# A change to a kernel

A Trainium2 kernel in raw Bass. Each change is traced through the code before it is run; then its result is given, and at the end why.

## The inputs

From the reference program:

~~~python
D_MODEL = 1024
BATCH = 1
SEQ = 512
DEPTH = 1
CHUNK = 64
EPS = 1e-6
D_MIX = D_MODEL
D_A = D_MIX // 2
A_HEADS = 4
A_HEAD_DIM = D_A // A_HEADS
GMLP_BLOCK = 128
D_B = D_MIX - D_A
B_HEADS = 4
B_KEY_DIM = D_B // B_HEADS
B_VAL_DIM = D_B // B_HEADS
D_BK = B_HEADS * B_KEY_DIM
D_BV = B_HEADS * B_VAL_DIM
D_IN = 2 * D_A + 2 * D_BK + 2 * D_BV
N_GROUPS = 4
EXPERTS_PER_GROUP = 8
N_EXPERTS = N_GROUPS * EXPERTS_PER_GROUP
TOP_K_IN_GROUP = 2
D_EXPERT = D_MODEL // 2
MOE_BLOCK = 256
DEPTH_2 = 2
N_MIXERS = 4
CONV_WIDTH = 3
CONV_DIM = D_MODEL
DIL_WINDOWS = (128, 512, 2048)
DIL_RATES = (1, 4, 16)
DIL_HEADS = 8
DIL_HEAD_DIM = D_MODEL // DIL_HEADS
DIL_DIM = DIL_HEADS * DIL_HEAD_DIM
SWA_HALF = 128
SWA_Q_HEADS = 16
SWA_KV_HEADS = 4
SWA_HEAD_DIM = 64
SWA_DIM = SWA_Q_HEADS * SWA_HEAD_DIM
DIFF_HEADS = 8
DIFF_HEAD_DIM = D_MODEL // (2 * DIFF_HEADS)
DIFF_DIM = DIFF_HEADS * 2 * DIFF_HEAD_DIM
Q_BLOCK = 128
ROPE_THETA = 10000.0
NORM_EPS = 1e-6
SUBLN_EPS = 1e-5
def setup_inputs(seed=0):
    out = dict(first_inputs(seed))
    for name, value in second_inputs(seed + 1).items():
        if name != "x":
            out[name + "_2"] = value
    return out
def setup_inputs(seed=0):
    import zlib
    import numpy as np
    out = dict(_drawn_inputs(seed))
    spreads = {}
    factors = {'gmlp_v_gain': 2.936,
     'hgrn_lower_bounds': 4.022,
     'b_group_router': 6.424,
     'b_expert_router': 3.454,
     'norm_g_2': 5.666,
     'final_g_2': 2.822}
    for name, (base, spread) in spreads.items():
        noise = np.random.default_rng([zlib.crc32(name.encode()), seed]).standard_normal(out[name].shape)
        drawn = base * np.exp(spread * noise) if base else spread * noise
        out[name] = __import__('jax').numpy.asarray(drawn.astype(out[name].dtype))
    for name, factor in factors.items():
        out[name] = (out[name] * factor).astype(out[name].dtype)
    return out
~~~

## The kernel

This version passes the check below. Parts that the changes do not touch are left out, as marked.

~~~python
from contextlib import ExitStack
import numpy as np
import concourse.bass as bass
from concourse import mybir
F32 = mybir.dt.float32
F32R = mybir.dt.float32r
BF = mybir.dt.bfloat16
I32 = mybir.dt.int32
ALU = mybir.AluOpType
ACT = mybir.ActivationFunctionType
AX = mybir.AxisListType
D = 1024
NE = 32
CAP = 64
NOV = 12
NSLOT = (2 * NE + NOV) * CAP
# ... lines 17 to 23 stand in the diff
hi lo wdone tok turn nh nl tta ttd
lb q fsig f lf k scm b t e qe ke kd dec qb g i
kt_pe kt sc_pe sce scm_po st sta ot obe vvt uev hv ho gm_pe ga
cs md hres mp mpd
rt_pe rt_act lt mb ctl ovx wts12 gexp pc rx
wm0 wm1 wm2 wm3 wn0 wn1
# ... lines 30 to 36 stand in the diff
FEAT = {*range(0, 2), *range(P_C0, P_CO), P_DIL, *range(P_V + 2, P_DO)}
ORDER = {6: (2, 3, 0, 1), 7: (2, 3, 0, 1)}
def cno(i, n):
    return 4 * i + n if i < P_MOE else 33 + 4 * (i - P_C0) + n
C_WR = 32
def done(c):
    return c + 1 if c < C_WR else c
def program(nc, A, out):
    ctx = ExitStack()
    with ctx:
        def sb(name, shape, dt=F32):
            return ctx.enter_context(nc.sbuf_tensor(name, shape, dt))
        S = {n: ctx.enter_context(nc.semaphore("s_" + n)) for n in SEMS}
        s_rows = [ctx.enter_context(nc.semaphore(f"s_rows{p}")) for p in range(4)]
        s_un = [ctx.enter_context(nc.semaphore(f"s_un{p}")) for p in range(4)]
# ... lines 52 to 55 left out
        hres = same.enter_context(nc.sbuf_tensor("hres", [128, 4, D], F32))
        same.close()
        xlo = sb("xlo", [128, 4, D], F32R)
        cols = sb("cols", [128, N_COLS])
        ident = sb("ident", [128, 128])
        ones = sb("ones", [128, 128])
        sm = sb("sm", [128, 64])
        gate = sb("gate", [128, 2, D])
        mcol = sb("mcol", [128, 2, 2, 8])
        AR = 17152
        ar = same.enter_context(nc.sbuf_tensor("ar", [128, AR], F32))
# ... lines 67 to 74 left out
        def operands(name):
            return [top.enter_context(nc.sbuf_tensor(name + n, shape, F32R)) for n, shape in (
# ... lines 77 to 82 left out
        op_b = operands("b_")
        ps = ctx.enter_context(nc.psum_tensor("ps", [128, 8, 512], F32))
        y_d = nc.dram_tensor("y_scratch", [NSLOT, D], F32, kind="Internal").ap()
        def area(off, *shape):
            n = int(np.prod(shape))
            assert off + n <= AR, (off, shape)
            v = ar[:, off:off + n]
            if len(shape) == 2:
                v = v.rearrange("p (a b) -> p a b", a=shape[0])
            if len(shape) == 3:
                v = v.rearrange("p (a b c) -> p a b c", a=shape[0], b=shape[1])
            return v
        def f32(ap):
            return ap.bitcast(F32)
        def row(off, n):
            return A["rows"][:, off:off + n].partition_broadcast(128)
# ... lines 99 to 145 left out
        rs, rs2 = sm[:, 0:4], sm[:, 4:8]
# ... lines 147 to 177 left out
        ctl = rt[:, 32:64].bitcast(I32)
        ov = [area(4096, 4096), area(0, 4096)]
        xTg = [area(13056 + 2048 * j, 8, 256) for j in range(2)]
        i256 = w_flat[:, 0:256]
        OHr, fac = area(8192, 4, 256), area(9216, 256)
        sg, hh, hT = area(9472, 256), area(9728, 256), area(9984, 2, 128)
        xg3, xT3, OH3 = area(10240, 512), area(10752, 8, 64), area(11264, 4, 64)
        sg3, hh3, hT3, ysb3 = xg3[:, 0:256], xg3[:, 256:512], area(11264, 2, 128), area(10752, 512)
# ... lines 186 to 192 stand in the diff
        zz = [area(15368, 512), area(15880, 512)]
        qkd = [area(3072 * j, 6, 512) for j in range(2)]
        zT = [area(6144 + 512 * j, 512) for j in range(2)]
        vall = ring[:, free_ring[1], :].rearrange("p (t e) -> p t e", t=4)
        mask = area(8192, 1152)
        Sb = [area(9344 + 768 * j, 768) for j in range(2)]
        PT = area(10880, 512)
        sw = [area(11392 + 512 * j, 512) for j in range(2)]
        yTd = area(12416, 8, 512)
        x0d = area(0, 4, D)
        tmpd = [area(4096, 512), area(4608, 512)]
        cosT, sinT = gate[:, 0, 0:512], gate[:, 0, 512:1024]
# ... lines 205 to 211 stand in the diff
        TILES = [(h, r) for h in range(8) for r in range(7) if h < 6 or r < 6] + [(6, 6), (7, 6)]
        PROJ = (0, 1, 5)
        def tile_panel(g):
# ... lines 215 to 230 left out
        def tensor_program(pe):
            def mm(o, l, m, start, stop):
                return pe.matmul(o, l, m, start=start, stop=stop, skip_group_check=True)
            def turn(x, un, banks):
                for p in range(4):
                    pe.wait_ge(s_un[p], un)
                    for k in range(8):
                        t = pe.transpose(ps[:, banks[k], p * 128:(p + 1) * 128], x[:, p, k * 128:(k + 1) * 128],
                                         ident[:, :])
                        if p == 3:
                            t.then_inc(S["turn"], 1)
            def lead_panel(i, ops, nb, banks):
                NH, NL, WH, WL = ops
# ... lines 244 to 260 left out
            def feature_tiles(i, ops, banks, js, bank_free):
                NH, NL, WH, WL = ops
# ... lines 263 to 277 left out
            def token_panel(i, ops, b, nb=None):
                NH, NL, WH, WL = ops
                bank = b if isinstance(b, tuple) else (b, b + 1, b + 2, b + 3)
                for n, ch in enumerate(ORDER.get(i, (0, 1, 2, 3))):
# ... lines 282 to 284 left out
                    if n == 3:
# ... lines 286 to 288 left out
                        for t in range(4):
                            for kk in range(2):
                                k, o = 2 * ch + kk, ps[:, bank[t], :]
                                nh, nl = (a[:, k, t * 128:(t + 1) * 128] for a in (NH, NL))
# ... lines 293 to 389 left out
            for m, k in enumerate((4, 5, 6, 7, 0, 1, 2, 3)):
# ... lines 391 to 394 left out
                src = U_ if k < 4 else OB
# ... lines 396 to 412 left out
            NH, NL, WH, WL = op_a
# ... lines 414 to 451 left out
            def pick_third(b):
                for p in range(4):
                    for m, v in enumerate((f32(xhi[:, p, :]), f32(xlo[:, p, :]))):
                        first, end = p + m == 0, p + m == 4
                        mm(ps[0:64, b, :], OH3[:, p, :], v[:, 0:512], first, end)
                        t = mm(ps[64:128, b, :], OH3[:, p, :], v[:, 512:1024], first, end)
                return t
            def turn_third(b):
                for j in range(4):
                    t = pe.transpose(ps[:, b, j * 128:(j + 1) * 128], xg3[:, j * 128:(j + 1) * 128], ident[:, :])
                return t
            def up(x, b, pan):
                for k in range(8):
                    for j in range(2):
                        t = mm(ps[64 * j:64 * j + 64, b, :], x[:, k, :], pan[j][:, k * 512:(k + 1) * 512],
                               k == 0, k == 7)
                return t
            def turn_h(h, b):
                for c in range(2):
                    t = pe.transpose(ps[:, b, c * 128:(c + 1) * 128], h[:, c * 128:(c + 1) * 128], ident[:, :])
                return t
            def down(h, b, pan):
                for q in range(4):
                    for j in range(2):
                        t = mm(ps[64 * j:64 * j + 64, b, :], h[:, q % 2, (q // 2) * 64:(q // 2) * 64 + 64],
                               pan[:, q * 1024 + j * 512:q * 1024 + j * 512 + 512], q == 0, q == 3)
                return t
# ... lines 479 to 496 left out
            n_over, third = read_ctl(pe)
            for n in range(NE):
# ... lines 499 to 530 left out
                if n + 4 < NE:
                    if n % 4 == 0:
                        pe.wait_ge(S["m_fac"], g + 2)
                        pe.wait_ge(S["m_rs"], g + 1)
                        factors(7).then_inc(S["m_row"], 1)
                    pe.wait_ge(S["m_oh"], g + 2)
                    pe.wait_ge(S["m_xt"], 4 + n)
                    pe.wait_ge(S["t_xg"], n + 1)
                    pick(n % 4, 3, (xhi, xlo)).then_inc(S["m_gx"], 1)
                pe.wait_ge(S["m_hh"], n + 1)
                if n:
# ... lines 542 to 568 stand in the diff
                        pe.wait_ge(S["cv"], j + 1)
                def free_x(j, c=c):
                    if c:
                        pe.wait_ge(S["zc"], j + 1)
                def free_b(j, c=c):
                    pe.wait_ge(S["cc"], 4 * c + j + 1)
                def free_z(j, c=c):
                    pe.wait_ge(S["xr"], 4 * c + j + 1)
                i = P_C0 + 4 * c
                if c == 0:
                    lead_panel(i, op_b, N_CV, (0, 1, 2, 3))
# ... lines 580 to 674 left out
        def banks_of(tb):
            return (3, 4, 5, 6, 7, 0, 1, 2) if tb == T_RT else range(8)
        def read_ctl(e):
            n_over = e.value_load(ctl[0:1, 0:1], min_val=0, max_val=NOV)
            bits = [e.value_load(ctl[0:1, 28 + j:29 + j], min_val=0, max_val=65535) for j in range(2)]
            return n_over, lambda n: (bits[n // 16] & (1 << (n % 16))) > 0
        def scalar_program(act):
# ... lines 682 to 700 left out
            def unit(x, ub, ready):
                def squares(p):
                    ready(p)
                    act.activation(x[:, p, :], hres[:, p, :], ACT.Square,
                                   accum_out=rs[:, p:p + 1]).then_inc(s_un[p], 1)
# ... lines 706 to 719 left out
            def turned(ops, gain, natural, tb):
                for k in range(8):
                    nh, src = ops[0][:, k, :], ps[:, banks_of(tb)[k], :]
                    act.wait_ge(S["turn"], tb + k + 1)
                    if natural:
                        nh, src = nh.rearrange("d (i p) -> d p i", p=4), src.rearrange("d (p i) -> d p i", p=4)
# ... lines 726 to 746 stand in the diff
            act.dma_start(cols[:, :], A["cols"]).then_inc(S["cols"], 16)
            act.dma_start(wsT[:, :, :], A["ws"]).then_inc(S["ws"], 16)
            unit(xs, U_IN, lambda p: act.wait_ge(s_rows[p], 16))
            hi(0, 0)
            hi(0, 1)
            act.wait_ge(S["cols"], 16)
            turned(op_a, cols[:, C_G1:C_G1 + 8], True, T_IN)
            act.dma_start(vg, row(R_VG, 512)).then_inc(S["ws"], 16)
            act.wait_ge(S["lb"], 3)
            act.activation(sm[:, 20:28], sm[:, 20:28], ACT.Exp).then_inc(S["lb"], 1)
# ... lines 757 to 866 left out
            def third_block(u):
                act.wait_ge(S["t_gx"], u + 1)
                act.activation(xg3, ps[:, 3, :], ACT.Copy).then_inc(S["t_xg"], 1)
                act.wait_ge(S["t_up"], u + 1)
                silu_gate(sg3, 0).then_inc(S["t_sg"], 1)
                act.wait_ge(S["t_d1"], u + 1)
                copy_h(hT3, 6).then_inc(S["t_ht"], 1)
                act.wait_ge(S["t_d2"], u + 1)
                act.activation(ysb3, ps[:, 1, :], ACT.Copy).then_inc(S["t_y"], 1)
            act.wait_ge(S["ctl"], 1)
            n_over, third = read_ctl(act)
            for n in range(NE):
# ... lines 879 to 887 left out
                with act.Else():
                    if n:
                        for v in ("t_xg", "t_sg", "t_ht", "t_y"):
                            act.wait_ge(S[v], n)
                        act.wait_ge(S["ty"], 32 * n)
                    for v in ("t_xg", "t_sg", "t_ht", "t_y"):
                        act.sem_inc(S[v], 1)
                    act.sem_inc(S["ty"], 32)
                if n:
                    result(n - 1)
                if n % 4 == 0 and n + 4 < NE:
                    act.wait_ge(S["m_row"], g + 2)
                    act.wait_ge(S["m_xt"], 4 + n)
                    act.activation(fac, ps[:, 7, 0:256], ACT.Copy).then_inc(S["m_rs"], 1)
# ... lines 902 to 946 stand in the diff
                    for j in range(4):
                        if i + q == P_C0:
# ... lines 949 to 954 left out
                        if q == 0:
                            if c:
                                act.wait_ge(S["xr"], j + 1)
                            evict(i, j, Cc[:, j, :], ACT.Copy, "cc", j)
                        if q == 3:
# ... lines 960 to 962 left out
                            evict(i + 3, j, zz[j % 2], ACT.Silu, "zc", 4 + j)
            def store_turned(y_t, yb):
                for k in range(8):
                    act.wait_ge(S["y"], yb + k + 1)
                    act.activation(op_b[0][:, k, :], y_t[:, k, :], ACT.Copy).then_inc(S["nh"], 1)
# ... lines 968 to 971 left out
                    next_hi(i, n)
            hi(P_DIL, 1)
# ... lines 974 to 980 stand in the diff
                w, o = sw[m % 2], ps[:, PROJ[g % 3], :]
                act.wait_ge(*tile_done(tile_panel(g), g % 4))
                if m >= 2:
                    act.wait_ge(S["qk"], m - 1)
                act.activation(w[0:64, :], o[64:128, :], ACT.Copy)
                act.activation(w[64:128, :], o[0:64, :], ACT.Copy).then_inc(S["sw"], 1)
# ... lines 987 to 991 left out
            def exp_scores(h, p):
                a, k = 4 * h + p, st[p % 2]
                act.wait_ge(S["att"], 9 * a + 4)
                act.activation(Sb[p % 2], Sb[p % 2], ACT.Exp, bias=k[:, 1:2], scale=scale,
                               accum_out=k[:, 2:3]).then_inc(S["att"], 1)
# ... lines 997 to 1037 left out
            for p in range(4):
                if p != 3:
                    act.wait_ge(S["hres"], 20 + p + 1)
                    act.activation(res[:, p, :], hres[:, p, :], ACT.Square,
                                   accum_out=rs[:, p:p + 1]).then_inc(s_un[p], 1)
                act.wait_ge(s_un[p], U_END + 2)
                act.activation(rs[:, p:p + 1], rs[:, p:p + 1], ACT.Sqrt).then_inc(s_un[p], 1)
        def vector_program(dve):
            def lo(i, n):
                c = C_WR if n is None else cno(i, n)
                feat = n is None or i in FEAT
                ops = op_a if c <= C_WR else op_b
# ... lines 1050 to 1057 left out
            def mean_square(p, a, ub):
                dve.wait_ge(s_un[p], ub + 1)
                dve.tensor_scalar(a[:, p:p + 1], a[:, p:p + 1], 1.0 / D, EPS, ALU.mult, ALU.add).then_inc(s_un[p], 1)
            def inverse(p, a, ub):
                dve.wait_ge(s_un[p], ub + 3)
                dve.reciprocal(a[:, p:p + 1], a[:, p:p + 1]).then_inc(s_un[p], 1)
# ... lines 1064 to 1066 left out
            def unit(x, ub, ready):
# ... lines 1068 to 1082 left out
                inverse(3, rs, ub)
                scaled(3)
            def turned(ops, gain, natural, tb, nb):
                for k in range(8):
                    nh, nl, src = ops[0][:, k, :], ops[1][:, k, :], ps[:, banks_of(tb)[k], :]
                    if natural:
                        nh, nl = nh.rearrange("d (i p) -> d p i", p=4), nl.rearrange("d (i p) -> d p i", p=4)
                        src = src.rearrange("d (p i) -> d p i", p=4)
                    dve.wait_ge(S["nh"], nb + k + 1)
                    dve.scalar_tensor_tensor(out=nl, in0=src, scalar=gain[:, k:k + 1], in1=f32(nh), op0=ALU.mult,
# ... lines 1093 to 1112 stand in the diff
            lo(0, 1)
            dve.wait_ge(S["cols"], 16)
            turned(op_a, cols[:, C_G1:C_G1 + 8], True, T_IN, N_IN)
            l0, l1 = cols[:, C_LB:C_LB + 4], cols[:, C_LB + 4:C_LB + 8]
# ... lines 1117 to 1123 left out
            dve.reciprocal(e1, e1).then_inc(S["lb"], 1)
# ... lines 1125 to 1260 left out
            for m, k in enumerate((4, 5, 6, 7, 0, 1, 2, 3)):
                gain = 1.0 if k < 4 else cols[:, C_OG + k - 4:C_OG + k - 3]
                dve.wait_ge(S["nh"], N_MIX + m + 1)
                dve.scalar_tensor_tensor(out=op_a[1][:, k, :].rearrange("d (p i) -> d i p", p=4),
                                         in0=ps[:, m, :].rearrange("d (i p) -> d i p", p=4), scalar=gain,
                                         in1=f32(op_a[0][:, k, :].rearrange("d (p i) -> d i p", p=4)), op0=ALU.mult,
                                         op1=ALU.subtract).then_inc(S["nl"], 1)
            def mod_end(l):
                dve.wait_ge(S["mp"], 3 * l + 1)
                dve.tensor_tensor(mcol[:, l, 1, :], ps[:, 0, 0:8], cols[:, C_BM + 16 * l:C_BM + 16 * l + 8],
                                  ALU.add).then_inc(S["mpd"], 1)
                dve.tensor_tensor(mcol[:, l, 0, :], ps[:, 0, 8:16], cols[:, C_BM + 16 * l + 8:C_BM + 16 * l + 16],
                                  ALU.add).then_inc(S["mpd"], 1)
                dve.wait_ge(S["mpd"], 5 * l + 2)
# ... lines 1275 to 1280 stand in the diff
                    g = gate[:, l, 512 * c:512 * c + 512]
                    dve.tensor_tensor(g, ps[:, (1, 2 if l else 6)[c], :], g, ALU.add).then_inc(S["mpd"], 1)
            def residual(c, j):
                h = hres[:, j, c * 512:c * 512 + 512]
                dve.wait_ge(*tile_done(6 + c, j))
                dve.tensor_tensor(h, ps[:, 4 * c + j, :], h, ALU.add).then_inc(S["hres"], 1)
# ... lines 1287 to 1432 left out
            signals(dve.tensor_copy(ctl[:, 0:1], incl[:, 31:32]), "ctl")
# ... lines 1434 to 1449 left out
            signals(dve.tensor_scalar(ctl[:, 1:1 + NOV], ji[:, 0:NOV], float(P_MOE), None, ALU.add), "ovx")
# ... lines 1451 to 1458 left out
            def third_block(u, slot0):
                dve.tensor_scalar(rel, sl_f, float(-slot0), None, ALU.add).then_inc(S["t_e"], 1)
                dve.wait_ge(S["t_e"], 9 * u + 1)
                if u:
                    dve.wait_ge(S["t_d2"], u)
                for p in range(4):
                    dve.tensor_scalar(OH3[:, p, :], i256[:, 0:64], rel[:, p:p + 1], None,
                                      ALU.is_equal).then_inc(S["t_e"], 1)
                for p in range(4):
                    dve.wait_ge(S["t_e"], 9 * u + 2 + p)
                    dve.scalar_tensor_tensor(out=OH3[:, p, :], in0=i256[:, 0:64], scalar=rel[:, 4 + p:5 + p],
                                             in1=OH3[:, p, :], op0=ALU.is_equal, op1=ALU.add).then_inc(S["t_e"], 1)
                for p in range(4):
                    dve.wait_ge(S["t_e"], 9 * u + 6 + p)
                    t = dve.tensor_scalar(OH3[:, p, :], OH3[:, p, :], rs[:, p:p + 1], None, ALU.mult)
                t.then_inc(S["t_oh"], 1)
                dve.wait_ge(S["t_tx"], u + 1)
                if u:
                    dve.wait_ge(S["t_up"], u)
                    dve.wait_ge(S["ty"], 32 * u)
                dve.tensor_tensor(xT3.rearrange("p (h j) s -> p h j s", h=2),
                                  ps[:, 6, :].rearrange("p (j h s) -> p h j s", j=4, h=2),
                                  bc(cols[:, C_G2:C_G2 + 8].rearrange("p (h j o) -> p h j o", h=2, o=1), 128, 2, 4, 64),
                                  ALU.mult).then_inc(S["t_xt"], 1)
                dve.wait_ge(S["t_sg"], u + 1)
                gated(hh3, sg3, 0).then_inc(S["t_hh"], 1)
            dve.wait_ge(S["ctl"], 1)
            n_over, third = read_ctl(dve)
            for n in range(NE):
# ... lines 1488 to 1494 left out
                with dve.Else():
# ... lines 1496 to 1500 left out
                    for v in ("t_oh", "t_xt", "t_hh"):
                        dve.sem_inc(S[v], 1)
                if n + 4 < NE:
                    dve.wait_ge(S["m_gx"], 5 + n)
                    dve.wait_ge(S["m_rs"], g + 2)
                    if g:
                        dve.wait_ge(S["m_up"], 4 * g)
                    scale_x(n % 4, 3, xTg[(g + 1) % 2]).then_inc(S["m_xt"], 1)
# ... lines 1509 to 1517 stand in the diff
                dve.tensor_tensor(hres[:, p, :], f32(xhi[:, p, :]), f32(xlo[:, p, :]), ALU.add).then_inc(S["hb"], 1)
            lo(P_C0, 0)
            lo(P_C0, 1)
            def pick(p, c):
                dve.wait_ge(s_yg[2 * p + c], 16)
                dve.wait_ge(S["hb"], p + 1)
                if c:
# ... lines 1525 to 1566 stand in the diff
                for q in range(4):
                    for j in range(4):
                        if i + q == P_C0:
                            if j < 2:
                                lo(i, j + 2)
                            elif j == 3:
                                lo(i + 1, 0)
# ... lines 1574 to 1579 stand in the diff
                            if t == 0:
                                dve.wait_ge(S["tt0"], 2)
                            dve.tensor_tensor(TT[:, j, 1:513], ps[:, 4 + j, :], Cc[:, j, :], ALU.mult).then_inc(S["xr"], 1)
                            kc = cols[:, C_CK + 3 * t:C_CK + 3 * t + 3]
                            dve.wait_ge(S["xr"], t + 1)
                            dve.tensor_scalar(CV[:, j, :], TT[:, j, 0:512], kc[:, 0:1], None, ALU.mult).then_inc(S["tt0"], 1)
                            for w in (1, 2):
                                dve.wait_ge(S["tt0"], 2 + 3 * t + w)
                                dve.scalar_tensor_tensor(out=CV[:, j, :], in0=TT[:, j, w:w + 512], scalar=kc[:, w:w + 1],
                                                         in1=CV[:, j, :], op0=ALU.mult, op1=ALU.add).then_inc(S["tt0"], 1)
# ... lines 1590 to 1592 left out
                            dve.tensor_tensor(CV[:, j, :], ps[:, j, :], CV[:, j, :], ALU.mult).then_inc(S["cv"], 1)
# ... lines 1594 to 1602 left out
            def project_out(i0, y_t, nb, hb, tb, l, tmps):
# ... lines 1604 to 1607 left out
                for c in range(2):
                    for n in range(4):
                        next_lo(i0 + c, n)
                    for j in range(4):
# ... lines 1612 to 1614 left out
                        if u >= 2:
                            dve.wait_ge(S["hres"], hb + u - 1)
                        dve.tensor_tensor(q, ps[:, 4 * c + j, :], gate[:, l, c * 512:c * 512 + 512],
                                          ALU.mult).then_inc(S["tm"], 1)
                        dve.wait_ge(S["tm"], tb + u + 1)
                        dve.tensor_tensor(h, q, h, ALU.add).then_inc(S["hres"], 1)
            project_out(P_CO, yTc, N_CO, 8, 0, 0, tmpc)
            mod_end(1)
# ... lines 1623 to 1629 stand in the diff
                m = 6 * h + r
                w, o = sw[m % 2], ps[:, PROJ[g % 3], :]
                q = qkd[h % 2][:, r, :]
# ... lines 1633 to 1702 left out
        def gpsimd_program(pool):
# ... lines 1704 to 1743 left out
            pool.tensor_scalar(e64, ii[:, 0:32], float(CAP), None, ALU.mult).then_inc(S["pc"], 1)
# ... lines 1745 to 1748 left out
            pool.memset(trib, 1.0).then_inc(S["pc"], 1)
            pool.wait_ge(S["pc"], 9)
            pool.affine_select(out=trib, in_=trib, compare_op=ALU.is_gt, fill=0.0, base=0, pattern=[[1, 128]],
# ... lines 1752 to 1760 stand in the diff
            for j in range(3):
                pool.wait_ge(S[f"y{j}"], 32 * len(range(j, NE, 3)))
            pool.wait_ge(S["ty"], 32 * NE)
            pool.wait_ge(S["yzero"], 16 * 11)
            for m in range(8):
                p, c = m // 2, m % 2
                pool.indirect_dma_start(
                    out=yg[m], out_offset=None, in_=y_d,
                    in_offset=bass.IndirectOffsetOnAxis(ap=slot_i[:, 4 * c + p:4 * c + p + 1], axis=0)
                ).then_inc(s_yg[m], 16)
            pool.dma_start(gate[:, 1, :], row(R_BG + 1024, 1024)).then_inc(S["bias"], 16)
# ... lines 1772 to 1774 left out
        def sync_program(sp):
# ... lines 1776 to 1812 left out
            n_over, third = read_ctl(sp)
            def store(b, y, sem):
                for q in range(2):
                    sp.dma_start(y_d[b * CAP:(b + 1) * CAP, 512 * q:512 * q + 512],
                                 y[64 * q:64 * q + 64, :]).then_inc(S[sem], 16)
            for n in range(NE):
                for m in range(3):
                    i = P_MOE + 3 * n + m + 8
                    if i < P_C0:
                        load(i)
                    if P_MOE + 3 * n + m == former[P_C0]:
                        load(P_C0)
                    if m == 1:
                        with sp.If(third(n)):
                            sp.wait_ge(S["t_y"], n + 1)
# ... lines 1828 to 1858 stand in the diff
            for p in range(4):
                sp.wait_ge(S["hres"], 16)
            sp.dma_start(gate[:, 0, :], A["rope"]).then_inc(S["rope"], 16)
            sp.dma_start(mask, A["mask"]).then_inc(S["rope"], 16)
            for i in range(P_DIL + 3, N_PANELS):
                load(i)
            sp.wait_ge(S["hres"], 24)
            sp.dma_start(fg2, row(R_FG2, 1024)).then_inc(S["fgain"], 16)
            o_v = out.rearrange("o (i p) d -> (o i) p d", p=4)
            for p in range(4):
                sp.wait_ge(s_un[p], U_END + 5)
# ... lines 1870 to 1879 left out
def lay_out(x, w):
# ... lines 1881 to 1889 left out
    for e in range(NE):
        g, u = feat(w["w_gate"][0, e]), feat(w["w_up"][0, e])
        for c in (0, 256):
            wp.append(np.concatenate([a[:, :, d:d + 128] for d in (c, c + 128) for a in (g, u)],
                                     axis=2).reshape(128, 4096))
# ... lines 1895 to 1903 left out
    fp = [np.concatenate(tiles[4 * q:4 * q + 4], axis=2).reshape(128, 4096) for q in range(14)]
# ... lines 1905 to 1907 left out
    def col(a):
        return a.reshape(-1, 128).T
    cols = np.concatenate([
        col(w["norm1_gain"]), col(w["norm2_gain"]), col(w["hgrn_lower_bounds"]), col(w["gmlp_b_s"]),
# ... lines 1912 to 1918 stand in the diff
         "ws": w["gmlp_w_s"][0].transpose(2, 0, 1),
         "wmod": w["w_mod_2"].reshape(16, 128, 3072),
         "wr": np.pad(np.concatenate([feat(w["w_group_router"][0]), feat(w["w_expert_router"][0])], axis=2),
                      ((0, 0), (0, 0), (0, 92)))}
    i_, p_ = np.arange(128), np.arange(4)
    s_of = (4 * i_[None, :] + p_[:, None]).reshape(-1).astype(f)
    inv = (np.float32(10000.0) ** (-np.arange(0, 128, 2, dtype=f) / f(128))).astype(f)
    ang = (inv[:, None] * s_of[None, :]).astype(f)
    co, si = np.cos(ang).astype(f), np.sin(ang).astype(f)
    m["rope"] = np.concatenate([np.concatenate([co, co]), np.concatenate([-si, si])], axis=1)
# ... lines 1929 to 1948 left out
~~~

## The check

Each version is built for the chip and then run in the instruction-level simulator with its race detector on. The run must end, and the outputs must be finite and agree with the reference within bounds. A version can fail by a data race, a semaphore race, a deadlock, NaN or inf, wrong values, a read of memory that it has not written, or a refusal by the build. The simulator fills memory that was never written with NaN and refuses most reads of bytes that still belong to an earlier tile.

## Change 1, to the kernel above

~~~diff
--- before.py
+++ after.py
@@ -17,7 +17,7 @@
 RING = 4
 EPS = 1e-6
 P_IN, P_OUT, P_MOE, P_C0, P_CO, P_DIL, P_DO, N_PANELS = 0, 6, 8, 104, 112, 114, 130, 132
-C_G1, C_G2, C_LB, C_BS, C_CK, C_NG, C_BM, C_C, C_OG, C_RB, C_PW, N_COLS = 0, 8, 16, 24, 28, 52, 68, 100, 108, 112, 113, 145
+C_G1, C_G2, C_LB, C_BS, C_CK, C_NG, C_BM, C_C, C_OG, C_RB, C_PW, C_FG, N_COLS = 0, 8, 16, 24, 28, 52, 68, 100, 108, 112, 113, 145, 153
 R_VG, R_FG, R_FG2, R_BG, N_ROWS = 0, 512, 1536, 2560, 4608
 SEMS = """
 const gm yzero cols ws wsm bias rt_w fgain rope
@@ -30,7 +30,7 @@
 xh xl hb m_e m_oh m_fac m_row m_rs m_gx m_xt m_up m_sg m_hh m_d1 m_ht m_d2 m_y y0 y1 y2
 t_e t_oh t_gx t_xg t_tx t_xt t_up t_sg t_hh t_d1 t_ht t_d2 t_y ty
 v_w0 v_w1
-cc tt0 xr cv y zc tm
+cc tt0 xr cv y zc tm fgsq fgc
 sw ra rb qk z vk scr att fl pt av
 """.split()
 P_V = P_DIL + 1
@@ -186,7 +186,8 @@
         ysb = [gate[:, 1, 0:512], gate[:, 1, 512:1024], area(12544, 512)]
         x0c = area(10248, 4, D)
         yg = [area(1024 * j, 1024) for j in range(8)]
-        fgr = area(8192, 1024)
+        fgr, fgsq = area(8192, 1024), area(9216, 1024)
+        eps_s = sm[:, 32:36]
         yTc = area(0, 8, 512)
         Cc, TT, CV = area(4096, 4, 512), area(6144, 4, 514), area(8200, 4, 512)
         tmpc = [area(14344, 512), area(14856, 512)]
@@ -205,7 +206,7 @@
         st = [sm[:, 8 + 4 * j:12 + 4 * j] for j in range(2)]
         scale = 128.0 ** -0.5
         fg2, res = area(4096, 1024), area(0, 4, D)
-        U_IN, U_RT, U_PK, U_DL, U_END = 0, 5, 10, 22, 27
+        U_IN, U_RT, U_PK, U_DL, U_END = 0, 5, 10, 23, 28
         N_IN, N_MIX, N_RT, N_CV, N_CO, N_DL, N_DO = 0, 8, 16, 24, 32, 40, 48
         T_IN, T_RT, T_CV, T_DL = 0, 8, 16, 24
         TOKENS = [2, 3, 4, 5, 6, 7, P_CO, P_CO + 1, P_V, P_V + 1, P_DO, P_DO + 1]
@@ -542,27 +543,30 @@
                     pe.wait_ge(S["m_ht"], n)
                 turn_h(hh, 4).then_inc(S["m_d1"], 1)
             down_main(NE - 1)
-            for j in range(NOV):
-                with pe.If(n_over > j):
-                    if j == 0:
-                        pe.wait_ge(S["t_y"], NE)
-                    pe.wait_ge(S["t_oh"], NE + j + 1)
-                    pick_third(3).then_inc(S["t_gx"], 1)
-                    pe.wait_ge(S["t_xg"], NE + j + 1)
-                    turn_third(6).then_inc(S["t_tx"], 1)
-                    pe.wait_ge(S["t_xt"], NE + j + 1)
-                    pe.wait_ge(S["v_w0"], 32 * j + 16)
-                    pe.wait_ge(S["v_w1"], 16 * j + 16)
-                    up(xT3, 0, ov).then_inc(S["t_up"], 1)
-                    pe.wait_ge(S["t_hh"], NE + j + 1)
-                    turn_h(hh3, 6).then_inc(S["t_d1"], 1)
-                    pe.wait_ge(S["t_ht"], NE + j + 1)
-                    pe.wait_ge(S["v_w0"], 32 * j + 32)
-                    down(hT3, 1, ov[0]).then_inc(S["t_d2"], 1)
-                    pe.wait_ge(S["t_y"], NE + j + 1)
+            def overflow(j):
+                if j == 0:
+                    pe.wait_ge(S["t_y"], NE)
+                pe.wait_ge(S["t_oh"], NE + j + 1)
+                pick_third(3).then_inc(S["t_gx"], 1)
+                pe.wait_ge(S["t_xg"], NE + j + 1)
+                turn_third(6).then_inc(S["t_tx"], 1)
+                pe.wait_ge(S["t_xt"], NE + j + 1)
+                pe.wait_ge(S["v_w0"], 32 * j + 16)
+                pe.wait_ge(S["v_w1"], 16 * j + 16)
+                up(xT3, 0, ov).then_inc(S["t_up"], 1)
+                pe.wait_ge(S["t_hh"], NE + j + 1)
+                turn_h(hh3, 6).then_inc(S["t_d1"], 1)
+                pe.wait_ge(S["t_ht"], NE + j + 1)
+                pe.wait_ge(S["v_w0"], 32 * j + 32)
+                down(hT3, 1, ov[0]).then_inc(S["t_d2"], 1)
+                pe.wait_ge(S["t_y"], NE + j + 1)
+            with pe.If(n_over > 0):
+                for j in range(NOV):
+                    with pe.If(n_over > j):
+                        overflow(j)
             pe.wait_ge(S["m_y"], NE)
             pe.wait_ge(S["t_y"], NE)
-            turn(x0c, U_PK + 12, banks_of(T_CV))
+            turn(x0c, U_PK + 9, banks_of(T_CV))
             for c in range(2):
                 def free_c(j, c=c):
                     if c:
@@ -726,21 +730,20 @@
                     act.activation(nh, src, ACT.Copy, scale=gain[:, k:k + 1]).then_inc(S["nh"], 1)
             def turned_shift(ops, l, natural, tb, nb, tmps):
                 def shifted(k):
-                    o, src = tmps[k % 2], ps[:, k, :]
+                    o, src = tmps[k % 4], ps[:, k, :]
                     if natural:
                         o, src = o.rearrange("d (i p) -> d p i", p=4), src.rearrange("d (p i) -> d p i", p=4)
                     act.wait_ge(S["turn"], tb + k + 1)
-                    if k >= 2:
-                        act.wait_ge(S["nl"], nb + k - 1)
+                    if k >= 4:
+                        act.wait_ge(S["nl"], nb + k - 3)
                     act.activation(o, src, ACT.Identity, scale=mcol[:, l, 0, k:k + 1],
                                    bias=mcol[:, l, 1, k:k + 1]).then_inc(S["tta"], 1)
+                shifted(1)
                 for k in range(8):
-                    if k % 2 == 0:
-                        shifted(k + 1)
-                        act.wait_ge(S["ttd"], 4 * l + k // 2 + 1)
-                    else:
-                        act.wait_ge(S["tta"], 4 * l + k // 2 + 1)
-                    act.activation(ops[0][:, k, :], tmps[k % 2], ACT.Copy).then_inc(S["nh"], 1)
+                    if k % 2 == 1 and k < 7:
+                        shifted(k + 2)
+                    act.wait_ge(S[("ttd", "tta")[k % 2]], 4 * l + k // 2 + 1)
+                    act.activation(ops[0][:, k, :], tmps[k % 4], ACT.Copy).then_inc(S["nh"], 1)
             def evict(i, j, dst, func, sem, bank):
                 act.wait_ge(*tile_done(i, j))
                 act.activation(dst, ps[:, bank, :], func).then_inc(S[sem], 1)
@@ -902,45 +905,45 @@
                 act.wait_ge(S["m_d1"], n + 1)
                 copy_h(hT, 4).then_inc(S["m_ht"], 1)
             result(NE - 1)
-            for j in range(NOV):
-                with act.If(n_over > j):
-                    third_block(NE + j)
+            with act.If(n_over > 0):
+                for j in range(NOV):
+                    with act.If(n_over > j):
+                        third_block(NE + j)
             hi(P_C0, 0)
             hi(P_C0, 1)
             act.activation(sm[0:1, 60:61], ones[0:1, 0:1], ACT.Sqrt)
+            act.wait_ge(S["fgain"], 16)
+            act.wait_ge(S["m_xt"], NE)
+            act.wait_ge(S["m_hh"], NE)
+            act.wait_ge(S["m_d2"], NE)
+            act.wait_ge(S["t_d2"], NE)
+            act.activation(fgsq, fgr, ACT.Square).then_inc(S["fgsq"], 1)
             def pk_root(p, a, n):
                 act.wait_ge(s_un[p], U_PK + n)
                 act.activation(a[:, p:p + 1], a[:, p:p + 1], ACT.Sqrt).then_inc(s_un[p], 1)
-            def pk_squares(p, a, n):
-                act.wait_ge(s_un[p], U_PK + n)
-                act.activation(x0c[:, p, :], hres[:, p, :], ACT.Square, accum_out=a[:, p:p + 1]).then_inc(s_un[p], 1)
+            def pk_squares(p):
+                act.wait_ge(s_un[p], U_PK + 2)
+                act.activation(x0c[:, p, :], hres[:, p, :], ACT.Square, accum_out=rs[:, p:p + 1]).then_inc(s_un[p], 1)
             def pk_unit(p):
-                act.wait_ge(s_un[p], U_PK + 11)
+                act.wait_ge(s_un[p], U_PK + 8)
                 act.activation(x0c[:, p, :], hres[:, p, :], ACT.Copy, scale=rs2[:, p:p + 1]).then_inc(s_un[p], 1)
-            pk_squares(0, rs, 2)
-            pk_root(0, rs, 4)
-            pk_squares(1, rs, 2)
-            pk_squares(0, rs2, 7)
-            pk_root(1, rs, 4)
-            pk_squares(2, rs, 2)
-            pk_squares(1, rs2, 7)
-            pk_root(0, rs2, 9)
+            pk_squares(0)
+            pk_squares(1)
+            pk_root(0, rs2, 6)
             pk_unit(0)
-            pk_root(2, rs, 4)
-            pk_squares(3, rs, 2)
-            pk_squares(2, rs2, 7)
-            pk_root(1, rs2, 9)
-            pk_root(3, rs, 4)
+            pk_squares(2)
+            pk_root(1, rs2, 6)
             pk_unit(1)
-            pk_squares(3, rs2, 7)
-            pk_root(2, rs2, 9)
+            pk_squares(3)
+            pk_root(2, rs2, 6)
             pk_unit(2)
-            pk_root(3, rs2, 9)
+            pk_root(3, rs2, 6)
             pk_unit(3)
+            for p in range(4):
+                pk_root(p, rs, 10)
             act.wait_ge(S["mpd"], 5)
-            turned_shift(op_b, 0, True, T_CV, N_CV, tmpc)
-            for p in range(4):
-                act.wait_ge(s_un[p], U_PK + 7)
+            act.wait_ge(S["fgc"], 1)
+            turned_shift(op_b, 0, True, T_CV, N_CV, tmpc + zz)
             for c in range(2):
                 i = P_C0 + 4 * c
                 for q in range(4):
@@ -974,7 +977,7 @@
             unit(x0d, U_DL, lambda p: act.wait_ge(S["hres"], 12 + p + 1))
             act.wait_ge(S["mpd"], 10)
             act.wait_ge(S["wdone"], done(cno(P_CO + 1, 3)))
-            turned_shift(op_b, 1, False, T_DL, N_DL, tmpd)
+            turned_shift(op_b, 1, False, T_DL, N_DL, tmpd + [area(5120, 512), area(5632, 512)])
             def rope(g):
                 h, r = TILES[g]
                 m = 6 * h + r
@@ -1093,20 +1096,20 @@
                                              op1=ALU.subtract).then_inc(S["nl"], 1)
             def turned_shift(ops, l, natural, tb, nb, tmps):
                 def shifted(k):
-                    o, src = tmps[k % 2], ps[:, k, :]
+                    o, src = tmps[k % 4], ps[:, k, :]
                     if natural:
                         o, src = o.rearrange("d (i p) -> d p i", p=4), src.rearrange("d (p i) -> d p i", p=4)
                     dve.wait_ge(S["turn"], tb + k + 1)
-                    if k >= 2:
-                        dve.wait_ge(S["nl"], nb + k - 1)
+                    if k >= 4:
+                        dve.wait_ge(S["nl"], nb + k - 3)
                     dve.tensor_scalar(o, src, mcol[:, l, 0, k:k + 1], mcol[:, l, 1, k:k + 1], ALU.mult,
                                       ALU.add).then_inc(S["ttd"], 1)
                 shifted(0)
                 for k in range(8):
-                    if k % 2 and k < 7:
-                        shifted(k + 1)
+                    if k % 2 == 0 and k < 6:
+                        shifted(k + 2)
                     dve.wait_ge(S["nh"], nb + k + 1)
-                    dve.tensor_tensor(ops[1][:, k, :], tmps[k % 2], f32(ops[0][:, k, :]),
+                    dve.tensor_tensor(ops[1][:, k, :], tmps[k % 4], f32(ops[0][:, k, :]),
                                       ALU.subtract).then_inc(S["nl"], 1)
             unit(xs, U_IN, lambda p: dve.wait_ge(s_rows[p], 16))
             lo(0, 0)
@@ -1275,6 +1278,10 @@
                 dve.scalar_tensor_tensor(out=mcol[:, l, 0, :], in0=mcol[:, l, 0, :], scalar=1.0,
                                          in1=cols[:, C_NG + 8 * l:C_NG + 8 * l + 8], op0=ALU.add,
                                          op1=ALU.mult).then_inc(S["mpd"], 1)
+                if l == 0:
+                    dve.wait_ge(S["mpd"], 3)
+                    dve.tensor_tensor(mcol[:, 0, 0, :], mcol[:, 0, 0, :], cols[:, C_FG:C_FG + 8],
+                                      ALU.mult).then_inc(S["fgc"], 1)
                 dve.wait_ge(S["bias"], 16 * l + 16)
                 for c in range(2):
                     dve.wait_ge(S["mp"], 3 * l + 2 + c)
@@ -1509,9 +1516,10 @@
                 if n % 4 == 3 and n + 5 < NE:
                     places(g + 2)
                     weigh(g + 2)
-            for j in range(NOV):
-                with dve.If(n_over > j):
-                    third_block(NE + j, NE * CAP + CAP * (NE + j))
+            with dve.If(n_over > 0):
+                for j in range(NOV):
+                    with dve.If(n_over > j):
+                        third_block(NE + j, NE * CAP + CAP * (NE + j))
             dve.wait_ge(S["m_gx"], NE)
             dve.wait_ge(S["t_gx"], NE)
             for p in range(4):
@@ -1525,42 +1533,45 @@
                     dve.wait_ge(s_un[p], U_PK + 1)
                 dve.scalar_tensor_tensor(out=hres[:, p, :], in0=yg[2 * p + c], scalar=w12[:, 4 * c + p:4 * c + p + 1],
                                          in1=hres[:, p, :], op0=ALU.mult, op1=ALU.add).then_inc(s_un[p], 1)
-            def norm(p):
-                inverse(p, rs, U_PK + 2)
-                dve.wait_ge(s_un[p], U_PK + 6)
-                dve.wait_ge(S["fgain"], 16)
+            def products(p):
+                dve.wait_ge(s_un[p], U_PK + 3)
+                dve.tensor_scalar(eps_s[:, p:p + 1], rs[:, p:p + 1], EPS / D, EPS * EPS, ALU.mult,
+                                  ALU.add).then_inc(s_un[p], 1)
+                dve.tensor_tensor_reduce(out=x0c[:, p, :], in0=x0c[:, p, :], in1=fgsq, scale=1.0, scalar=0.0,
+                                         op0=ALU.mult, op1=ALU.add, accum_out=rs2[:, p:p + 1]).then_inc(s_un[p], 1)
+                dve.wait_ge(s_un[p], U_PK + 5)
+                dve.scalar_tensor_tensor(out=rs2[:, p:p + 1], in0=rs2[:, p:p + 1], scalar=1.0 / D,
+                                         in1=eps_s[:, p:p + 1], op0=ALU.mult, op1=ALU.add).then_inc(s_un[p], 1)
+            def both(p):
+                dve.wait_ge(s_un[p], U_PK + 7)
+                dve.reciprocal(rs2[:, p:p + 1], rs2[:, p:p + 1]).then_inc(s_un[p], 1)
+            def normed(p):
+                dve.wait_ge(s_un[p], U_PK + 12)
                 dve.scalar_tensor_tensor(out=hres[:, p, :], in0=hres[:, p, :], scalar=rs[:, p:p + 1], in1=fgr,
                                          op0=ALU.mult, op1=ALU.mult).then_inc(s_un[p], 1)
             dve.wait_ge(S["wts12"], 1)
             pick(0, 0)
             pick(0, 1)
             pick(1, 0)
-            mean_square(0, rs, U_PK + 2)
             pick(1, 1)
-            norm(0)
+            dve.wait_ge(S["fgsq"], 1)
+            products(0)
             pick(2, 0)
-            mean_square(1, rs, U_PK + 2)
+            both(0)
             pick(2, 1)
-            norm(1)
-            mean_square(0, rs2, U_PK + 7)
+            products(1)
             pick(3, 0)
-            inverse(0, rs2, U_PK + 7)
-            mean_square(2, rs, U_PK + 2)
+            both(1)
             pick(3, 1)
-            norm(2)
-            mean_square(1, rs2, U_PK + 7)
-            mean_square(3, rs, U_PK + 2)
-            inverse(1, rs2, U_PK + 7)
-            norm(3)
-            mean_square(2, rs2, U_PK + 7)
-            inverse(2, rs2, U_PK + 7)
-            mean_square(3, rs2, U_PK + 7)
-            inverse(3, rs2, U_PK + 7)
-            turned_shift(op_b, 0, True, T_CV, N_CV, tmpc)
+            products(2)
+            both(2)
+            products(3)
+            both(3)
             for p in range(4):
-                dve.wait_ge(s_un[p], U_PK + 7)
-            dve.memset(TT[:, :, 0:1], 0.0).then_inc(S["tt0"], 1)
-            dve.memset(TT[:, :, 513:514], 0.0).then_inc(S["tt0"], 1)
+                mean_square(p, rs, U_PK + 8)
+            for p in range(4):
+                inverse(p, rs, U_PK + 8)
+            turned_shift(op_b, 0, True, T_CV, N_CV, tmpc + zz)
             step = 0
             for c in range(2):
                 i = P_C0 + 4 * c
@@ -1574,6 +1585,13 @@
                         else:
                             next_lo(i + q, j)
                         t = 4 * c + j
+                        if q == 0 and c == 0:
+                            normed(j)
+                        if q == 0 and t == 3:
+                            for p in range(4):
+                                dve.wait_ge(s_un[p], U_PK + 13)
+                            dve.memset(TT[:, :, 0:1], 0.0).then_inc(S["tt0"], 1)
+                            dve.memset(TT[:, :, 513:514], 0.0).then_inc(S["tt0"], 1)
                         if q == 1:
                             dve.wait_ge(*tile_done(i + 1, j))
                             dve.wait_ge(S["cc"], t + 1)
@@ -1623,7 +1641,7 @@
             lo(P_DIL, 1)
             unit(x0d, U_DL, lambda p: dve.wait_ge(S["hres"], 12 + p + 1))
             dve.wait_ge(S["mpd"], 10)
-            turned_shift(op_b, 1, False, T_DL, N_DL, tmpd)
+            turned_shift(op_b, 1, False, T_DL, N_DL, tmpd + [area(5120, 512), area(5632, 512)])
             dve.wait_ge(S["rope"], 32)
             def rope(g):
                 h, r = TILES[g]
@@ -1752,9 +1770,10 @@
                                channel_multiplier=-1).then_inc(S["pc"], 1)
             pool.wait_ge(S["ctl"], 1)
             n_over, third = read_ctl(pool)
-            for j in range(NOV):
-                with pool.If(n_over > j):
-                    pool.wait_ge(S["ty"], 32 * (NE + j + 1))
+            with pool.If(n_over > 0):
+                for j in range(NOV):
+                    with pool.If(n_over > j):
+                        pool.wait_ge(S["ty"], 32 * (NE + j + 1))
             pool.wait_ge(S["ovx"], 1)
             pool.wait_ge(S["m_d2"], NE)
             pool.wait_ge(S["m_y"], NE)
@@ -1828,31 +1847,35 @@
                             store(NE + n, ysb3, "ty")
                 sp.wait_ge(S["m_y"], n + 1)
                 store(n, ysb[n % 3], f"y{n % 3}")
-            for j in range(NOV):
-                with sp.If(n_over > j):
-                    sp.wait_ge(S["ovx"], 1)
-                    e0_ = sp.value_load(ctl[0:1, 1 + j:2 + j], min_val=P_MOE, max_val=P_MOE + 3 * NE - 3)
-                    def expert(s, k, e0_=e0_):
-                        return sp.dma_start(ov[s], A["wts"][bass.ds(e0_ + k, 1), :, :].rearrange("o p c -> p (o c)"))
-                    if j == 0:
-                        sp.wait_ge(S["m_d2"], NE)
-                        sp.wait_ge(S["t_d2"], NE)
-                    else:
-                        sp.wait_ge(S["t_d2"], NE + j)
-                    expert(0, 0).then_inc(S["v_w0"], 16)
-                    expert(1, 1).then_inc(S["v_w1"], 16)
-                    sp.wait_ge(S["t_up"], NE + j + 1)
-                    expert(0, 2).then_inc(S["v_w0"], 16)
-                    sp.wait_ge(S["t_y"], NE + j + 1)
-                    store(2 * NE + j, ysb3, "ty")
-                    sp.wait_ge(S["ty"], 32 * (NE + j + 1))
+                if n == NE - 4:
+                    sp.wait_ge(S["m_row"], NE // 4)
+                    sp.dma_start(fgr, row(R_FG, 1024)).then_inc(S["fgain"], 16)
+            def overflow(j):
+                sp.wait_ge(S["ovx"], 1)
+                e0_ = sp.value_load(ctl[0:1, 1 + j:2 + j], min_val=P_MOE, max_val=P_MOE + 3 * NE - 3)
+                def expert(s, k):
+                    return sp.dma_start(ov[s], A["wts"][bass.ds(e0_ + k, 1), :, :].rearrange("o p c -> p (o c)"))
+                if j == 0:
+                    sp.wait_ge(S["m_d2"], NE)
+                    sp.wait_ge(S["t_d2"], NE)
+                else:
+                    sp.wait_ge(S["t_d2"], NE + j)
+                expert(0, 0).then_inc(S["v_w0"], 16)
+                expert(1, 1).then_inc(S["v_w1"], 16)
+                sp.wait_ge(S["t_up"], NE + j + 1)
+                expert(0, 2).then_inc(S["v_w0"], 16)
+                sp.wait_ge(S["t_y"], NE + j + 1)
+                store(2 * NE + j, ysb3, "ty")
+                sp.wait_ge(S["ty"], 32 * (NE + j + 1))
+            with sp.If(n_over > 0):
+                for j in range(NOV):
+                    with sp.If(n_over > j):
+                        overflow(j)
             sp.wait_ge(S["m_d2"], NE)
             sp.wait_ge(S["m_y"], NE)
-            sp.wait_ge(S["m_hh"], NE)
             for j in range(3):
                 sp.wait_ge(S[f"y{j}"], 32 * len(range(j, NE, 3)))
             sp.wait_ge(S["ty"], 32 * NE)
-            sp.dma_start(fgr, row(R_FG, 1024)).then_inc(S["fgain"], 16)
             sp.wait_ge(s_yg[7], 16)
             for i in range(P_C0 + 1, P_DIL + 3):
                 load(i)
@@ -1912,7 +1935,7 @@
         w["conv_k_2"][0].reshape(3, 8, 128).transpose(2, 1, 0).reshape(128, 24), col(w["norm_g_2"]),
         col(w["b_mod_2"][:, 0:2048]), col(w["c_2"]), col(w["hgrn_out_gain"]),
         np.pad(np.concatenate([w["b_group_router"][0], w["b_expert_router"][0]]), (0, 92)).reshape(128, 1),
-        np.tile((2.0 ** (np.arange(32) % 16)).astype(f), (128, 1))], axis=1)
+        np.tile((2.0 ** (np.arange(32) % 16)).astype(f), (128, 1)), col(w["final_gain"])], axis=1)
     rows = np.concatenate([w["gmlp_v_gain"].ravel(), w["final_gain"], w["final_g_2"],
                            w["b_mod_2"][:, 2048:].ravel()]).reshape(1, N_ROWS)
     m = {"x": x, "wts": np.stack(wp), "cols": cols, "rows": rows,
~~~

### Trace

1. Hunks in order.
 - Constants: C_FG=145, N_COLS=153. New semaphores fgsq and fgc.
 - Arena: fgr stays at 8192..9216, fgsq is 9216..10240, eps_s is sm[:,32:36]. U_DL=23, U_END=28.
 - PE: overflow wrapped in an outer If; the turn of x0c waits U_PK+9.
 - ScalarE: four-slot turned_shift; overflow If; fgsq Square; new pk order; tmps `tmpc + zz` and `tmpd + [5120, 5632]`.
 - VectorE: the same shift; fgc product in mod_end; overflow If; products, both, normed; TT memsets moved into the loop.
 - Pool: outer If. SP: fgr load moved to n == NE-4; overflow If; m_hh wait removed.
 - Host: col(final_gain) appended to cols.

2. Does the column table agree? The last block is the 32-wide tile at 113..145, and the new 8 columns follow at 145..153. `col` gives channel k*128+d at [d,k], the layout C_NG uses. The offsets agree.

3. Is the algebra right? With S1 = sum h² and S2 = sum h²·fg², the old chain gives h·fg/sqrt(m1·m2), where m1 = S1/D+EPS and m2 = S2/(D·m1)+EPS. The product m1·m2 is S2/D + EPS·S1/D + EPS². eps_s is rs·EPS/D + EPS², and rs2 becomes S2/D + eps_s, then root and reciprocal. x0c is h·rs2 without fg; fg enters through `mcol[:, 0, 0, :]` times C_FG, and the bias is untouched. normed later writes h·rs·fgr with rs = 1/sqrt(m1). The values are equal up to rounding.

4. s_un counts relative to U_PK: picks 1 and 2; pk_squares waits 2, gives 3; products waits 3, gives 4 and 5, waits 5, gives 6; pk_root(rs2, 6) gives 7; both waits 7, gives 8; pk_unit waits 8, gives 9; mean_square with ub U_PK+8 waits 9, gives 10; pk_root(rs, 10) gives 11; inverse waits 11, gives 12; normed waits 12, gives 13. 10+13 is U_DL=23, and five steps of unit give U_END=28. The PE wait of 9 follows pk_unit. Every increment after the first pick's is preceded by a wait on the one before it or by the same queue, so no wait in this chain is met by a rival.

5. Can the two engines lock in this stretch? VectorE issues picks 00, 01, 10, 11, waits fgsq, then products(0), which needs only pk_squares(0). both(0) needs pk_root(0). products(1) needs pk_squares(1), issued before that root. both(1) needs pk_squares(2) to get past, and pick(2,1) is already issued. both(2) needs pk_squares(3), and pick(3,1) is already issued. ScalarE's four late roots need mean_square, which needs pk_unit(p); normed comes after all inverses. No cycle.

6. May fgr be loaded at n=28 over OHr (8192..9216)? SP first passes `sp.wait_ge(S["m_y"], n + 1)`, 29, for the store, then m_row ≥ 8. The factors run at n=0,4,...,24 after the first, so the eighth is the last. Result 28 needs expert 28's down, which is behind the last pick (n=27) in the PE queue; the Trainium skill's tensor engine page says matmuls complete in program order. The last places/weigh is at n=23, since `n + 5 < NE`. ov ends at 8192 and OH3 starts at 11264. Loop-body lines left out are not judged.

7. Does the fgsq write hit live MoE bytes? It covers fac, sg, hh and hT (9216..10240). fac is read by scale_x, and m_xt reaches 4+28=32; sg is read by gated, m_hh 32; hh and hT are read by PE, m_d2 32 coming after both. ScalarE waits all three, plus fgain 16. ScalarE's own earlier writes are ordered through these readers.

8. fgain has a second +16 for fg2, but SP issues that after hres 24, far past the Square. VectorE no longer waits fgain 16; it waits fgsq, which follows fgain 16, so normed's read of fgr is ordered.

9. x0c (10248..14344) is first written by pk_squares after s_un 12, behind s_yg and the pool's waits on y0..y2 and ty. tensor_tensor_reduce is in place over the same element pattern, both inputs in SBUF from partition 0; fp32 accumulation. eps_s sits outside the printed uses 0..16, 20..28 and 60 of sm; other uses are left out.

10. turned_shift by hand. VectorE: shifted(0), shifted(2), nh 1, sub 0, sub 1, then shifted(4) after nl 1, sub 2, sub 3, shifted(6) after nl 3. ScalarE: shifted(1), ttd 1, copy 0, shifted(3), tta 1, copy 1, ttd 2, copy 2, shifted(5) after nl 2, tta 2, copy 3, ttd 3, copy 4, shifted(7) after nl 4, tta 3, and so on to copy 7 after tta 4. Each slot reuse of distance 4 waits the subtraction of k-4, which itself waited that copy. nl 2 needs nh 2, already issued; nl 4 needs nh 4, likewise. No cycle, no overwrite. Bank k is read by one engine only.

11. New slots: zz is 15368..16392 over xTg[1], whose last PE read precedes the turns both engines wait for. zz's next writer, the q=3 evict, waits tile_done, which depends on the operands built from those slots. For l=1, 5120..6144 was Cc; its readers finished before the hres counts that unit waits. x0d ends at 4096 and zT starts at 6144. qkd[1] is rewritten by VectorE after nh.

12. Is mcol ready for VectorE, which has no wait on fgc? No mod_end(0) call is printed from the expert loop on, so it lies earlier. VectorE runs in strict FIFO and has since waited on its own later increments, such as U_PK+5 in products. ScalarE waits fgc 1. The in-place product waits mpd 3, the third increment, given just before it.

13. The moved memsets: TT is 6144..8200, so j=3 overlaps fgr at 8192..8199, and CV (8200..10248) covers fgr and fgsq. At c=0, j=3, all four s_un 13 waits precede the memsets, and `dve.wait_ge(S["tt0"], 2)` at q=1 sees both. The removed ScalarE wait of U_PK+7 guarded nothing that ScalarE writes in printed lines: Cc covers yg only, whose picks are done.

14. The removed m_hh wait on SP is implied by m_d2 NE. The nested Ifs keep bodies and counts: n_over=0 skips all, otherwise the same j run.

15. Weighing: no fault follows. The riskiest access is the early fgr DMA over OHr, closed by m_row 8 together with m_y 29. Residual doubt is the new reduce instruction and sm columns in lines left out. A pass is forecast.

Verdict before the run: it passes the check (chance of passing: 82 in 100).

### Result

The version passed the check.

## Why change 1 passed

A near version failed with a data race:

~~~text
RaceCondition: Single-core race (core 0)
WRITE(ar) without proper synchronization with prior op READ(ar) which is DVE instruction #567, but this WRITE is only synchronized with DVE instructions through #560.
Prior Instruction I-16482 : DVE TensorScalarPtr wait:S[s_un3]>=22 out=[dt.float32@hres_set+3072:[[4096, 128], [1, 1024]]] in=[dt.float32@hres_set+3072:[[4096, 128], [1, 1024]], dt.float32@sm_set+3:[[64, 128], [1, 1]], dt.float32@ar_set+8192:[[17152, 128], [1, 1024]]] op0=AluOpType.mult reverse0=False op1=AluOpType.mult reverse1=False apply_transpose=False is_tensor_scalar_addr=False is_scalar_tensor_tensor=True is_tensor_tensor_scan=False negate_second_output=False  update:S[s_un3]++1
[cut]
~~~

From that version to this one:

~~~diff
--- before.py
+++ after.py
@@ -1589,4 +1589,6 @@
                             normed(j)
                         if q == 0 and t == 3:
+                            for p in range(4):
+                                dve.wait_ge(s_un[p], U_PK + 13)
                             dve.memset(TT[:, :, 0:1], 0.0).then_inc(S["tt0"], 1)
                             dve.memset(TT[:, :, 513:514], 0.0).then_inc(S["tt0"], 1)
~~~

The new order lets the final-gain scaling run late, inside the conv loop, so the TT border memsets now follow `normed(j)` on VectorE. `TT` starts at 6144 with rows of 514, so `TT[:, 3, 513]` is word 6144 + 1542 + 513 = 8199. `fgr` is 8192..9216 and `normed` reads all of it. Column 0 lands at 6144, 6658, 7172 and 7686, clear of `fgr`.

What keeps this right is `dve.wait_ge(s_un[p], U_PK + 13)` for all four p ahead of the memsets. `normed(3)` waits 22 (U_PK+12) and raises `s_un[3]` to 23.

The near version lacks only that loop. Its message names the earlier read: wait `S[s_un3]>=22`, input `ar_set+8192` over 1024 words, update `S[s_un3]++1`, which is `normed(3)`. The write is not named; likely it is the second memset, the one touching 8199.

The rule comes from the message: on VectorE a write over an earlier read needs a wait or an explicit drain, even though both are on one engine. The Trainium skill's Vector page measures only same-engine read-after-write as unsafe; it does not measure this write-after-read, so harm on the chip is not run.

Before the change, `dve.wait_ge(s_un[p], U_PK + 7)` before the memsets did the same work.

The trace in hindsight. The forecast was right. Step 13 decided it: it found the overlap at 8192..8199 and closed it with the four waits that precede the memsets, exactly the lines that the near version lacks. The counts in step 4 (10 + 13 = 23) and the slot order in step 10 recount correctly. Step 15 named the early `fgr` DMA as the riskiest access; the near run broke at the memsets instead. Step 6 rested partly on left-out loop lines, step 12 on an unprinted `mod_end(0)` call, step 9 on unseen `sm` uses. The pass settles for the checker the doubts about the reduce instruction and those columns.

To carry over. When a late read of a shared arena area is moved next to writes of an overlapping buffer on the same VectorE queue, compute the exact words of each write and find the wait or explicit drain before it that covers the reader.
